# A change to a kernel

A Trainium2 kernel in Tile for eight cores. Each change is traced through the code before it is run; then its result is given, and at the end why.

## The inputs

From the reference program:

~~~python
D_MODEL = 1024
BATCH = 1
SEQ = 512
DEPTH = 1
D_CONV = D_MODEL
CONV_WIDTH = 3
HEAD_DIM = 64
N_HEADS = D_MODEL // HEAD_DIM
N_KV_HEADS = N_HEADS // 8
GROUP = N_HEADS // N_KV_HEADS
WINDOW = 128
BLOCK = 128
N_BUCKETS = 32
MAX_DISTANCE = 128
D_FF = 4 * D_MODEL
EPS = 1e-6
NEG_INF = -1e30
Q_COLS = N_HEADS * HEAD_DIM
KV_COLS = N_KV_HEADS * HEAD_DIM
IN_COLS = 3 * D_CONV + Q_COLS + 2 * KV_COLS + 2 * D_MODEL
SPLITS = (D_CONV, 2 * D_CONV, 3 * D_CONV,
          3 * D_CONV + Q_COLS,
          3 * D_CONV + Q_COLS + KV_COLS,
          3 * D_CONV + Q_COLS + 2 * KV_COLS,
          3 * D_CONV + Q_COLS + 2 * KV_COLS + D_MODEL)
kernel_name = "hybrid_conv_swa_gated_block"
_drawn_inputs = setup_float32
def setup_float32(seed: int = 0) -> dict:
    key = jax.random.key(0)
    ks = jax.random.split(key, 14)
    f32 = jnp.float32
    nrm = lambda k, shape, scale: jax.random.normal(k, shape, f32) * scale
    return {
        "x": nrm(ks[0], (BATCH, SEQ, D_MODEL), 1.0),
        "attn_norm_g": 1.0 + nrm(ks[1], (DEPTH, D_MODEL), 0.05),
        "w_in": nrm(ks[2], (DEPTH, D_MODEL, IN_COLS), D_MODEL ** -0.5),
        "conv_w": nrm(ks[3], (DEPTH, CONV_WIDTH, D_CONV), CONV_WIDTH ** -0.5),
        "w_conv_out": nrm(ks[4], (DEPTH, D_CONV, D_MODEL), D_CONV ** -0.5),
        "attn_sinks": nrm(ks[5], (DEPTH, N_HEADS), 0.5),
        "rel_bias": nrm(ks[6], (N_BUCKETS, N_HEADS), 0.5),
        "w_attn_out": nrm(ks[7], (DEPTH, Q_COLS, D_MODEL), Q_COLS ** -0.5),
        "w_o": nrm(ks[8], (DEPTH, D_MODEL, D_MODEL), D_MODEL ** -0.5),
        "mlp_norm_g": 1.0 + nrm(ks[9], (DEPTH, D_MODEL), 0.05),
        "w_up": nrm(ks[10], (DEPTH, D_MODEL, D_FF), D_MODEL ** -0.5),
        "w_down": nrm(ks[11], (DEPTH, D_FF, D_MODEL), D_FF ** -0.5),
        "final_norm_g": 1.0 + nrm(ks[12], (D_MODEL,), 0.05),
    }
def setup_float32(seed=0):
    import zlib
    import numpy as np
    out = dict(_drawn_inputs(seed))
    spreads = {}
    factors = {'attn_sinks': 8.0}
    for name, (base, spread) in spreads.items():
        noise = np.random.default_rng([zlib.crc32(name.encode()), seed]).standard_normal(out[name].shape)
        drawn = base * np.exp(spread * noise) if base else spread * noise
        out[name] = __import__('jax').numpy.asarray(drawn.astype(out[name].dtype))
    for name, factor in factors.items():
        out[name] = (out[name] * factor).astype(out[name].dtype)
    return out
def setup_inputs():
    return {k: jnp.asarray(v).astype(jnp.bfloat16) for k, v in setup_float32(0).items()}
~~~

## The kernel

This version passes the check below.

~~~python
import numpy as np
import ml_dtypes
import concourse.bass as bass
from concourse import mybir
BF = mybir.dt.bfloat16
F32 = mybir.dt.float32
ACT = mybir.ActivationFunctionType
ALU = mybir.AluOpType
EIGHT = ("core_a", "core_b", "hbm")
EPS = 1e-6
D = 1024
ORDER = """
sqD sqA sd dg CT TA cTE TB tA0 BP tA2 Xh0 CW tA3 warm1456 bpE cwE tA1 tab0 Xh1 Xh2 Xh3 brv TR snk g2h Qa0 KVa0
snkP KVa1 xlE KVb0 L_cbr Qb0 L_wux Qa1 Qc0 Qb1 KVc0 Qd0 KVd0 L_wuc KVb1 qA0 Qc1 BQ0 BQ1 kE0 KVc1 bqE1 KVd1
L_fold bqE0 VT1 S0 L_wga S1 kE1 VT0 vE1 Qd1 MX10 vE0 UX1 qA1 MX11 EX10 L_wco UX0 MX01 uxE1 EX11 MX00 L_wub
EX01 NR10 UC0 NR11 EX00 NR01 uxE0 L_wo NR00 PT10 PT01 S2 pe0 pE01 PT00 S3 pE10 L_wao PT11 UC1 pE00 pE11 c10
MX31 L_wgc AV0 c20 AV1 EX31 UB0 MX20 aE0 aE1 c30 Xa0 MX21 GA0 zE0 EX21 MX30 Xz0 UB1 Xq H_wup0 EX20 NR21 gaE0
pe1 EX30 GC0 NR31 c11 L_wup0 NR30 YA0 NR20 gcE0 c21 YC0 yaE0 PT31 PT21 ycE0 GC1 pE31 pE21 mx0 c31 Xm0 VT2 VT3
WR0 PT30 vE2 vE3 PT20 zE1 gcE1 GA1 pE30 Xz1 pE20 AV2 AV3 aE2 WO0 aE3 Xa1 gaE1 x1A0 YC1 Xx0 H_wup1 tab warm1080
ycE1 L_wup1 YA1 x1D0 Xo0 H_wdn0 U01 L_wdn0 yaE1 U00 rA01 mx1 L_wdn1 rD01 U02 rA00 xp0 rD00 U03 Xm1 H_sel rA02
rD02 XR0 rA03 L_sel xrA0 WR1 rD03 FN0 L_gf D0001 v0 D0000 xrD0 dE0001 D0010 dE0000 D0011 dE0010 WO1 dE0011
Xr000 Xr001 FR001 D0111 x1A1 FR000 FS000 Xx1 x1D1 dE0111 FS001 uA000 D0110 Xo1 uA001 FE00 w000 FF00 w001 D0101
sd00 fin001 D0100 fin000 dE0110 Xf00 xp1 U111 dE0101 Xr011 dE0100 U100 Xr010 FR010 U131 out00 U121 rA111 XR1
U110 rA121 rD111 xrA1 rD121 FS010 rA131 rA100 FN1 rD131 U120 uA010 rD100 rA110 w010 FR011 U130 rA120 v1 rD110
FS011 rD120 rA130 U101 xrD1 uA011 rD130 FE01 rA101 FF01 D1000 sd01 rD101 D1011 fin010 dE1000 D1010 w011 dE1011
fin011 D1001 Xf01 D1101 dE1010 dE1001 D1100 Xr101 dE1101 Xr100 D1110 dE1100 D1111 Xr110 dE1110 out01 FR100
FS100 dE1111 Xr111 FR101 FS101 uA100 Xs111 FR110 FS110 uA101 w100 FE10 uA110 FF10 w101 FR111 FS111 sd10 FT111
w110 FE11 fin101 warm566 fin100 uA111 Xf10 FF11 w111 sd11 fin111 fin110 Xf11 out10 Xf11b out11 out11b
""".split()
def input_shard_spec():
    return {
        "x": (None, EIGHT, None),
        "conv_w": (None, None, EIGHT),
        "w_conv_out": (None, None, EIGHT),
        "w_attn_out": (None, None, EIGHT),
        "w_o": (None, None, EIGHT),
        "w_up": (None, None, EIGHT),
        "w_down": (None, EIGHT, None),
        "mlp_norm_g": (None, EIGHT),
        "attn_sinks": (None, EIGHT),
        "rel_bias": (None, EIGHT),
    }
def _bucket(dist):
    n = np.maximum(dist, 0)
    ratio = np.log(np.maximum(n, 16).astype(np.float32) / 16) / np.log(128 / 16)
    large = np.minimum(16 + (ratio * 16).astype(np.int32), 31)
    return np.where(n < 16, n, large).astype(np.int32)
def _consts():
    bf = ml_dtypes.bfloat16
    cb = np.zeros((128, 384), np.float32)
    sel = np.zeros((128, 4, 192), np.float32)
    cb[:, 0:128] = np.eye(128)
    cb[:, 128:256] = np.eye(128)[::-1]
    cb[:, 256:384] = 2.0 * np.eye(128)
    for q in range(4):
        for a in range(128):
            sel[a, q, 64 + 4 * (a % 16) + q] = 1.0
    fold = np.zeros((128, 128), np.float32)
    for a in range(128):
        fold[a, a - a % 4 : a - a % 4 + 4] = 1.0
    oh = np.zeros((33, 384), np.float32)
    for m in range(384):
        dist = 255 - m
        if 0 <= dist < 128:
            oh[int(_bucket(np.array(dist))), m] = 1.0
        else:
            oh[32, m] = -1e30
    return cb.astype(bf), sel.astype(bf), fold, oh.astype(bf)
def kernel(tc, ins, outs):
    nc = tc.nc
    out = outs[0]
    G = [list(range(8))]
    cb_np, sel_np, fold_np, oh_np = _consts()
    cb_d = nc.inline_tensor(cb_np, name="cst_bf")
    sel_d = nc.inline_tensor(sel_np, name="cst_sel")
    fold_d = nc.inline_tensor(fold_np, name="cst_fold")
    oh_d = nc.inline_tensor(oh_np, name="cst_oh")
    from contextlib import ExitStack
    with ExitStack() as es:
        P = es.enter_context(tc.sbuf_pool(name="sb", bufs=1))
        PS = es.enter_context(tc.psum_pool(name="ps", bufs=7))
        PW = es.enter_context(tc.psum_pool(name="psw", bufs=1))
        def sb(shape, dt, name):
            return P.tile(shape, dt, name=name)
        def psum(shape, name):
            return PS.tile(shape, F32, name=name, tag="b")
        xs = sb([64, 1024], BF, "xs")
        cb = sb([128, 384], BF, "cb")
        sel = sb([128, 4, 192], BF, "sel")
        fold = sb([128, 128], F32, "fold")
        oh = sb([33, 384], BF, "oh")
        rb = sb([33, 2], BF, "rb")
        rows = sb([8, 128], BF, "rows")
        cwr = sb([3, 128], BF, "cwr")
        g2c = sb([128, 1], BF, "g2c")
        sink = sb([128, 2], BF, "sink")
        gf = sb([128, 256], BF, "gf")
        wkv = sb([128, 8, 128], BF, "wkv")
        wq, wub, wuc, wux, wgc, wga = [sb([128, 8, 128], BF, n) for n in ("wq", "wub", "wuc", "wux", "wgc", "wga")]
        wco, wao, wo = [sb([128, 8, 128], BF, n) for n in ("wco", "wao", "wo")]
        wup = sb([128, 8, 512], BF, "wup")
        wdn = sb([128, 4, 1024], BF, "wdn")
        hl = [sb([128, 128], BF, f"hl{n}") for n in range(4)]
        hg = [sb([128, 8, 128], BF, f"hg{n}") for n in range(4)]
        xl = sb([128, 512], BF, "xl")
        xr = sb([128, 8, 64], BF, "xr")
        zT = [sb([128, 256], BF, f"zT{j}") for j in range(2)]
        zg = [sb([128, 8, 256], BF, f"zg{j}") for j in range(2)]
        aT = [sb([128, 256], BF, f"aT{j}") for j in range(2)]
        ag = [sb([128, 8, 256], BF, f"ag{j}") for j in range(2)]
        mT = [sb([128, 256], BF, f"mT{j}") for j in range(2)]
        mg = [sb([128, 8, 256], BF, f"mg{j}") for j in range(2)]
        x1T = [sb([128, 256], BF, f"x1T{j}") for j in range(2)]
        x1s = [sb([128, 256], BF, f"x1s{j}") for j in range(2)]
        x1g = [sb([128, 8, 256], BF, f"x1g{j}") for j in range(2)]
        x1o = [sb([128, 8, 2, 16], BF, f"x1o{j}") for j in range(2)]
        part = [[[sb([128, 512], BF, f"part{j}{i}{h}") for h in range(2)] for i in range(2)] for j in range(2)]
        recv = [[[sb([128, 512], BF, f"recv{j}{i}{h}") for h in range(2)] for i in range(2)] for j in range(2)]
        fin = [[sb([128, 256], BF, f"fin{j}{i}") for i in range(2)] for j in range(2)]
        fing = [[sb([128, 8, 256], BF, f"fing{j}{i}") for i in range(2)] for j in range(2)]
        fing2 = sb([128, 8, 256], BF, "fing2")
        part2 = [sb([128, 256], BF, f"part2{c}") for c in range(2)]
        recv2 = [sb([128, 256], BF, f"recv2{c}") for c in range(2)]
        flat = lambda a: [t for b in a for t in (flat(b) if isinstance(b, list) else [b])]
        shared = hg + [xr] + zg + ag + mg + x1g + x1o + flat(recv) + flat(fing) + [fing2] + recv2
        cc = es.enter_context(tc.collective(replica_groups=G, shared_outs=[t[:] for t in shared], sems=29))
        sems = iter(cc.sems)
        es.enter_context(tc.manual_schedule())
        def bcast(dst, src, **kw):
            s = next(sems)
            inc = cc.remote_dma_broadcast_einops(dst[:], src[:], remote_sem=s, **kw)
            cc.wait_inc(s, inc, acquire=[dst[:]])
        AGP = dict(repeat="R (p k) f -> S (R p) k f", sizes=dict(k=8))
        win = ins["w_in"][0].rearrange("(k p) c -> p k c", p=128)
        SP, AC, PE, DV, PO = nc.sync, nc.scalar, nc.tensor, nc.vector, nc.gpsimd
        SP.dma_start(out=xs[:], in_=ins["x"][0])
        AC.dma_start(out=cb[:, 0:128], in_=cb_d[:, 0:128])
        AC.dma_start(out=oh[:], in_=oh_d[:, :])
        AC.dma_start(out=rb[0:32, :], in_=ins["rel_bias"][:, :])
        pid = SP.partition_id()
        kv = pid // 4
        PO.memset(rb[32:33, :], 1.0)
        PO.dma_start(out=rows[:], in_=ins["attn_norm_g"][0].rearrange("(k p) -> k p", p=128))
        PO.dma_start(out=cwr[:], in_=ins["conv_w"][0])
        PO.dma_start(out=g2c[:], in_=ins["mlp_norm_g"].rearrange("o p -> p o"))
        PO.dma_start(out=sink[:], in_=ins["attn_sinks"][0:1, :].to_broadcast([128, 2]))
        SP.dma_start(out=wkv[:, :, 0:64], in_=win[:, :, bass.ds(kv * 64 + 4096, 64)])
        SP.dma_start(out=wkv[:, :, 64:128], in_=win[:, :, bass.ds(kv * 64 + 4224, 64)])
        SP.dma_start(out=wq[:], in_=win[:, :, bass.ds(pid * 128 + 3072, 128)])
        ident = cb[:, 0:128]
        flip = cb[:, 128:256]
        ident2 = cb[:, 256:384]
        epst = sb([128, 1], F32, "epst")
        dmy = sb([128, 1], F32, "dmy")
        DV.memset(epst[:], EPS)
        AC.activation(out=dmy[:], in_=epst[:], func=ACT.Abs_reciprocal_sqrt)
        wm = sb([128, 512], BF, "wm")
        DV.memset(wm[:], 0.0)
        wps = PW.tile([128, 512], F32, name="wps")
        def warm(cols):
            while cols > 0:
                c = min(cols, 512)
                PE.matmul(wps[:, 0:c], lhsT=wm[:, 0:128], rhs=wm[:, 0:c], start=True, stop=True)
                cols -= c
        warm(8 * 512 + 256)
        qT = sb([128, 2, 512], BF, "qT")
        vt = sb([128, 4, 192], BF, "vt")
        DV.memset(qT[64:128, :, :], 0.0)
        DV.memset(vt[:], 0.0)
        pe = sb([128, 514], F32, "pe")
        PO.memset(pe[:, 0:2], 0.0)
        op, ps = {}, {}
        def stage(name):
            def deco(f):
                op[name] = f
                return f
            return deco
        junkA, junkD = [sb([128, 768], BF, f"junk{n}") for n in "AD"]
        junkF = sb([128, 256], F32, "junkF")
        kT = sb([128, 512], BF, "kT")
        sT = [[sb([128, 257], F32, f"sT{b}{h}") for h in range(2)] for b in range(4)]
        bias = [sb([128, 256], F32, f"bias{h}") for h in range(2)]
        sinkf = sb([128, 2], F32, "sinkf")
        brow = sb([2, 384], BF, "brow")
        brev = sb([128, 2, 256], BF, "brev")
        g1 = sb([128, 8], F32, "g1")
        cw = sb([128, 3], F32, "cw")
        g2h = sb([128, 1], F32, "g2h")
        def load(name, dst, src, first=None):
            @stage("L_" + name)
            def _():
                SP.dma_start(out=dst, in_=src)
            @stage("H_" + name)
            def _():
                PO.memset(first if first is not None else dst[:, 0, 0:1], 0.0)
        wcol = lambda o: win[:, :, bass.ds(pid * 128 + o, 128)]
        wupv = ins["w_up"][0].rearrange("(k p) c -> p k c", p=128)
        wdnv = ins["w_down"][0].rearrange("(k p) c -> p k c", p=128)
        load("cbr", cb[:, 128:], cb_d[:, 128:], first=cb[:, 128:129])
        load("wuc", wuc[:], wcol(1024))
        load("wux", wux[:], wcol(2048))
        load("wub", wub[:], wcol(0))
        load("wga", wga[:], wcol(5376))
        load("wgc", wgc[:], wcol(4352))
        load("wao", wao[:], ins["w_attn_out"][0].rearrange("(p k) c -> p k c", p=128))
        load("wco", wco[:], ins["w_conv_out"][0].rearrange("(p k) c -> p k c", p=128))
        load("wo", wo[:], ins["w_o"][0].rearrange("(p k) c -> p k c", p=128))
        load("fold", fold[:], fold_d[:, :], first=fold[:, 0:1])
        load("sel", sel[:], sel_d[:, :, :])
        load("gf", gf[:], ins["final_norm_g"].rearrange("(q f) -> q f", q=4).unsqueeze(0).to_broadcast([32, 4, 256]), first=gf[:, 0:1])
        load("wup0", wup[:, :, 0:256], wupv[:, :, 0:256], first=wup[:, 0, 0:1])
        load("wup1", wup[:, :, 256:512], wupv[:, :, 256:512], first=wup[:, 0, 256:257])
        load("wdn0", wdn[:, 0:2], wdnv[:, 0:2], first=wdn[:, 0, 0:1])
        load("wdn1", wdn[:, 2:4], wdnv[:, 2:4], first=wdn[:, 2, 0:1])
        @stage("BP")
        def _():
            ps["bp"] = psum([128, 512], "bp")
            PE.matmul(ps["bp"][0:2, 0:384], lhsT=rb[:, :], rhs=oh[:, :], start=True, stop=True)
        @stage("CT")
        def _():
            ps["cT"] = psum([128, 8], "cT_ps")
            PE.matmul(ps["cT"][:], lhsT=rows[:], rhs=cb[0:8, 0:8], start=True, stop=True)
        @stage("CW")
        def _():
            ps["cw"] = psum([128, 3], "cw_ps")
            PE.matmul(ps["cw"][:], lhsT=cwr[:], rhs=cb[0:3, 0:3], start=True, stop=True)
        @stage("cwE")
        def _():
            DV.tensor_copy(out=cw[:], in_=ps["cw"][:])
        @stage("bpE")
        def _():
            AC.copy(out=brow[:], in_=ps["bp"][0:2, 0:384])
        @stage("brv")
        def _():
            for h in range(2):
                a = brow[h : h + 1, :]
                if h == 1:
                    PO.memset(cb[:, 128:129], 0.0)
                PO.dma_start(out=brev[:, h, :], in_=bass.AP(a.tensor, a.offset, [[a.ap[0][0], 1], [1, 128], [1, 256]]))
        @stage("cTE")
        def _():
            DV.tensor_copy(out=g1[:], in_=ps["cT"][:])
        def bq(h):
            @stage(f"BQ{h}")
            def _():
                ps["bq", h] = psum([128, 256], "bq")
                PE.matmul(ps["bq", h][:], lhsT=flip, rhs=brev[:, h, :], start=True, stop=True)
            @stage(f"bqE{h}")
            def _():
                if h == 0:
                    AC.copy(out=bias[h][:], in_=ps["bq", h][:])
                else:
                    DV.tensor_copy(out=bias[h][:], in_=ps["bq", h][:])
        bq(0)
        bq(1)
        @stage("snk")
        def _():
            DV.tensor_copy(out=sinkf[:], in_=sink[:])
        @stage("snkP")
        def _():
            for b in range(4):
                for h in range(2):
                    PO.tensor_copy(out=sT[b][h][:, 256:257], in_=sink[:, h : h + 1])
        sa, sc, rs = [sb([64, 1], F32, n) for n in ("sa", "sc", "rs")]
        dg = sb([64, 64], BF, "dg")
        @stage("sqA")
        def _():
            AC.activation(out=junkA[0:64, 0:256], in_=xs[:, 0:256], func=ACT.Square, accum_out=sa[:])
        @stage("sqD")
        def _():
            DV.tensor_tensor_reduce(out=junkD[0:64, :], in0=xs[:, 256:], in1=xs[:, 256:], scale=1.0 / D, scalar=EPS, op0=ALU.mult, op1=ALU.add, accum_out=sc[:])
        @stage("sd")
        def _():
            AC.activation(out=rs[:], in_=sa[:], func=ACT.Abs_reciprocal_sqrt, scale=1.0 / D, bias=sc[:])
        @stage("dg")
        def _():
            DV.tensor_scalar(out=dg[:], in0=ident[0:64, 0:64], scalar1=rs[:], scalar2=None, op0=ALU.mult)
        def T(n):
            p = ps["T", n] = psum([128, 4, 64], f"tp{n}")
            for k in range(4):
                kk = 4 * n + k
                PE.matmul(p[:, k, :], lhsT=xs[:, kk * 128 : (kk + 1) * 128], rhs=dg[:], start=True, stop=True)
        op["TA"] = lambda: T(0)
        op["TB"] = lambda: T(1)
        def evac(c):
            src = lambda: ps["T", c // 2][:, 2 * (c % 2) : 2 * (c % 2) + 2, :]
            @stage(f"tA{c}")
            def _():
                if c < 2:
                    DV.tensor_tensor(out=hl[c][:].rearrange("p (k t) -> p k t", k=2), in0=src(), in1=g1[:, 2 * c : 2 * c + 2].unsqueeze(2).to_broadcast([128, 2, 64]), op=ALU.mult)
                else:
                    for k in range(2):
                        AC.activation(out=hl[c][:, 64 * k : 64 * k + 64], in_=src()[:, k, :], func=ACT.Copy, scale=g1[:, 2 * c + k : 2 * c + k + 1])
            op[f"Xh{c}"] = lambda: bcast(hg[c], hl[c], repeat="R p f -> S p R f")
        for c in range(4):
            evac(c)
        @stage("TR")
        def _():
            ps["TR"] = psum([128, 8, 64], "tr")
            for k in range(8):
                PE.matmul(ps["TR"][:, k, :], lhsT=xs[:, k * 128 : (k + 1) * 128], rhs=ident[0:64, 0:64], start=True, stop=True)
        @stage("xlE")
        def _():
            AC.copy(out=xl[:].rearrange("p (k t) -> p k t", k=8), in_=ps["TR"][:])
        op["Xq"] = lambda: bcast(xr, xl, rearrange="R p (S t) -> S p R t")
        def hx(k, j):
            return hg[k // 2][:].rearrange("p r (k t) -> p r k t", k=2)[:, 4 * j : 4 * j + 4, k % 2, :]
        def qkv(j):
            t = slice(256 * j, 256 * j + 256)
            def proj(n, w):
                def part(c):
                    @stage(f"{n}{'abcd'[c]}{j}")
                    def _():
                        if c == 0:
                            ps[n, j] = psum([128, 256], "kp" if n == "KV" else "qp")
                        for k in range(2 * c, 2 * c + 2):
                            PE.matmul(ps[n, j][:], lhsT=w[:, k, :], rhs=hx(k, j), start=k == 0, stop=k == 7)
                for c in range(4):
                    part(c)
            proj("KV", wkv)
            proj("Q", wq)
            @stage(f"kE{j}")
            def _():
                AC.copy(out=kT[:, t], in_=ps["KV", j][:])
            @stage(f"qA{j}")
            def _():
                for h in range(2):
                    AC.mul(out=qT[0:64, h, t], in_=ps["Q", j][64 * h : 64 * h + 64, :], mul=0.125)
        qkv(0)
        qkv(1)
        def block(b):
            t = slice(128 * b, 128 * b + 128)
            l = 0 if b > 0 else 128
            k0 = l // 128
            @stage(f"VT{b}")
            def _():
                p = ps["V", b] = psum([128, 64], "vp")
                PE.matmul(p[:], lhsT=kT[:, t], rhs=ident[:, 64:128], start=True, stop=True)
            @stage(f"vE{b}")
            def _():
                AC.copy(out=vt[:, b, 64:128], in_=ps["V", b][:])
            @stage(f"S{b}")
            def _():
                p = ps["S", b] = psum([128, 2, 256], "s")
                for h in range(2):
                    PE.matmul(p[:, h, l:], lhsT=qT[:, h, t], rhs=kT[:, 128 * (b - 1) + l : 128 * b + 128], start=True, stop=True)
            mx, nm, sm, rc = [[sb([128, 1], F32, f"{n}{b}{h}") for h in range(2)] for n in ("mx", "nm", "sm", "rc")]
            p_ = [sb([128, 257], BF, f"p{b}{h}") for h in range(2)]
            dgs = [sb([128, 128], BF, f"dgs{b}{h}") for h in range(2)]
            pT = [sb([128, 2, 128], BF, f"pT{b}{h}") for h in range(2)]
            def soft(h):
                @stage(f"MX{b}{h}")
                def _():
                    DV.tensor_tensor_reduce(out=sT[b][h][:, l:256], in0=ps["S", b][:, h, l:], in1=bias[h][:, l:], scale=1.0, scalar=sinkf[:, h : h + 1], op0=ALU.add, op1=ALU.max, accum_out=mx[h][:])
                    DV.tensor_scalar(out=nm[h][:], in0=mx[h][:], scalar1=-1.0, scalar2=None, op0=ALU.mult)
                @stage(f"EX{b}{h}")
                def _():
                    AC.activation(out=p_[h][:, l:], in_=sT[b][h][:, l:], func=ACT.Exp, bias=nm[h][:], accum_out=sm[h][:])
            soft(0)
            soft(1)
            def attn(h):
                @stage(f"NR{b}{h}")
                def _():
                    DV.reciprocal(out=rc[h][:], in_=sm[h][:])
                    DV.tensor_scalar(out=dgs[h][:], in0=ident, scalar1=rc[h][:], scalar2=None, op0=ALU.mult)
                @stage(f"PT{b}{h}")
                def _():
                    p = ps["PT", b, h] = psum([128, 2, 128], "pt")
                    for kt in range(k0, 2):
                        PE.matmul(p[:, kt, :], lhsT=p_[h][:, 128 * kt : 128 * kt + 128], rhs=dgs[h][:], start=True, stop=True)
                @stage(f"pE{b}{h}")
                def _():
                    (DV.tensor_copy if h == 0 else AC.copy)(out=pT[h][:, k0:, :], in_=ps["PT", b, h][:, k0:, :])
            attn(0)
            attn(1)
            @stage(f"AV{b}")
            def _():
                p = ps["AV", b] = psum([128, 128], "av")
                for h in range(2):
                    for kt in range(k0, 2):
                        PE.matmul(p[:], lhsT=vt[:, b - 1 + kt, 64 - 64 * h : 192 - 64 * h], rhs=pT[h][:, kt, :], start=h == 0 and kt == k0, stop=h == 1 and kt == 1)
            @stage(f"aE{b}")
            def _():
                AC.copy(out=aT[b // 2][:, 128 * (b % 2) : 128 * (b % 2) + 128], in_=ps["AV", b][:])
        for b in range(4):
            block(b)
        first = {f"{j}{i}": int(ORDER.index(f"uA{j}{i}1") < ORDER.index(f"uA{j}{i}0")) for j in range(2) for i in range(2)}
        def half(j):
            t = slice(256 * j, 256 * j + 256)
            def proj(name, w):
                @stage(f"{name}{j}")
                def _():
                    p = ps[name, j] = psum([128, 256], "pj")
                    for k in range(8):
                        PE.matmul(p[:], lhsT=w[:, k, :], rhs=hx(k, j), start=k == 0, stop=k == 7)
            op[f"Xa{j}"] = lambda: bcast(ag[j], aT[j], **AGP)
            proj("UC", wuc)
            proj("UX", wux)
            proj("UB", wub)
            ux = sb([128, 256], F32, f"ux{j}")
            t1 = sb([128, 256], F32, f"t1{j}")
            o = 256 * j
            @stage(f"uxE{j}")
            def _():
                AC.copy(out=ux[:], in_=ps["UX", j][:])
            @stage(f"pe{j}")
            def _():
                DV.tensor_tensor(out=pe[:, o + 2 : o + 258], in0=ps["UC", j][:], in1=ux[:], op=ALU.mult)
            @stage(f"c1{j}")
            def _():
                DV.tensor_scalar(out=t1[:], in0=pe[:, o + 2 : o + 258], scalar1=cw[:, 2:3], scalar2=None, op0=ALU.mult)
            @stage(f"c2{j}")
            def _():
                DV.scalar_tensor_tensor(out=t1[:], in0=pe[:, o + 1 : o + 257], scalar=cw[:, 1:2], in1=t1[:], op0=ALU.mult, op1=ALU.add)
            @stage(f"c3{j}")
            def _():
                DV.scalar_tensor_tensor(out=t1[:], in0=pe[:, o : o + 256], scalar=cw[:, 0:1], in1=t1[:], op0=ALU.mult, op1=ALU.add)
            @stage(f"zE{j}")
            def _():
                DV.tensor_tensor(out=zT[j][:], in0=ps["UB", j][:], in1=t1[:], op=ALU.mult)
            op[f"Xz{j}"] = lambda: bcast(zg[j], zT[j], **AGP)
            gt = [sb([128, 256], F32, f"gt{n}{j}") for n in range(2)]
            proj("GC", wgc)
            proj("GA", wga)
            @stage(f"gcE{j}")
            def _():
                AC.activation(out=gt[0][:], in_=ps["GC", j][:], func=ACT.Tanh, scale=0.5)
            @stage(f"gaE{j}")
            def _():
                AC.activation(out=gt[1][:], in_=ps["GA", j][:], func=ACT.Tanh, scale=0.5)
            m1, m2 = [sb([128, 256], F32, f"m{n}{j}") for n in (1, 2)]
            @stage(f"YA{j}")
            def _():
                p = ps["YA", j] = psum([128, 256], "ya")
                for k in range(8):
                    PE.matmul(p[:], lhsT=wao[:, k, :], rhs=ag[j][:, k, :], start=k == 0, stop=k == 7)
            @stage(f"yaE{j}")
            def _():
                DV.scalar_tensor_tensor(out=m2[:], in0=gt[1][:], scalar=1.0, in1=ps["YA", j][:], op0=ALU.add, op1=ALU.mult)
            @stage(f"YC{j}")
            def _():
                p = ps["YC", j] = psum([128, 256], "yc")
                for k in range(8):
                    PE.matmul(p[:], lhsT=wco[:, k, :], rhs=zg[j][:, k, :], start=k == 0, stop=k == 7)
            @stage(f"ycE{j}")
            def _():
                DV.scalar_tensor_tensor(out=m1[:], in0=gt[0][:], scalar=1.0, in1=ps["YC", j][:], op0=ALU.add, op1=ALU.mult)
            @stage(f"mx{j}")
            def _():
                DV.tensor_tensor(out=mT[j][:], in0=m1[:], in1=m2[:], op=ALU.add)
            op[f"Xm{j}"] = lambda: bcast(mg[j], mT[j], **AGP)
            @stage(f"WR{j}")
            def _():
                p = ps["WO", j] = psum([128, 256], "o")
                PE.matmul(p[:], lhsT=ident2, rhs=xr[:, 4 * j : 4 * j + 4, :], start=True, stop=False)
            @stage(f"WO{j}")
            def _():
                p = ps["WO", j]
                for k in range(8):
                    PE.matmul(p[:], lhsT=wo[:, k, :], rhs=mg[j][:, k, :], start=False, stop=k == 7)
            perm = lambda a: a[:].rearrange("p (i s t) -> p s i t", i=2, s=8)
            nat = lambda a: a[:].rearrange("p (s i t) -> p s i t", i=2, s=8)
            @stage(f"x1A{j}")
            def _():
                AC.activation(out=perm(x1s[j]), in_=nat(ps["WO", j]), func=ACT.Copy, scale=g2h[:])
            @stage(f"x1D{j}")
            def _():
                DV.tensor_scalar(out=perm(x1T[j]), in0=nat(ps["WO", j]), scalar1=0.5, scalar2=None, op0=ALU.mult)
            op[f"Xx{j}"] = lambda: bcast(x1g[j], x1s[j], repeat="R p f -> S p R f")
            op[f"Xo{j}"] = lambda: bcast(x1o[j], x1T[j], rearrange="R p (i S t) -> S p R i t", sizes=dict(i=2))
            ff = sb([128, 4, 256], BF, f"ff{j}")
            def up(m, i):
                n = f"{j}{m}" if i is None else f"{j}{m}{i}"
                tt = slice(0, 256) if i is None else slice(128 * i, 128 * i + 128)
                w = tt.stop - tt.start
                r = sb([128, w], F32, f"r{n}")
                @stage(f"U{n}")
                def _():
                    p = ps["U", j, m, i] = psum([128, w], "up")
                    for k in range(8):
                        PE.matmul(p[:], lhsT=wup[:, k, 128 * m : 128 * m + 128], rhs=x1g[j][:, k, tt], start=k == 0, stop=k == 7)
                @stage(f"rA{n}")
                def _():
                    AC.activation(out=r[:], in_=ps["U", j, m, i][:], func=ACT.Relu)
                @stage(f"rD{n}")
                def _():
                    DV.tensor_tensor(out=ff[:, m, tt], in0=ps["U", j, m, i][:], in1=r[:], op=ALU.mult)
            for m in range(4):
                for i in (None,) if j == 0 else (0, 1):
                    up(m, i)
            wdh = wdn[:].rearrange("p m (q h c) -> p m h q c", q=4, h=2)
            def down(i, h):
                def piece(c):
                    @stage(f"D{j}{i}{h}{c}")
                    def _():
                        p = ps["D", j, i, h, c] = psum([128, 256], "dn")
                        for m in range(4):
                            PE.matmul(p[:], lhsT=ff[:, m, 128 * i : 128 * i + 128], rhs=wdh[:, m, h, 2 * c : 2 * c + 2], start=m == 0, stop=m == 3)
                    @stage(f"dE{j}{i}{h}{c}")
                    def _():
                        dst = part2[c][:] if j and i and h else part[j][i][h][:, 256 * c : 256 * c + 256]
                        (DV.tensor_copy if c == 0 else AC.copy)(out=dst, in_=ps["D", j, i, h, c][:])
                piece(0)
                piece(1)
                RS = dict(rearrange="R (S t) d -> S (R t) d")
                if j and i and h:
                    op["Xr111"] = lambda: bcast(recv2[0], part2[0], **RS)
                    op["Xs111"] = lambda: bcast(recv2[1], part2[1], **RS)
                else:
                    op[f"Xr{j}{i}{h}"] = lambda: bcast(recv[j][i][h], part[j][i][h], **RS)
            for i in range(2):
                for h in range(2):
                    down(i, h)
            x1p = sb([128, 2, 128], BF, f"x1p{j}")
            x1r = sb([128, 256], BF, f"x1r{j}")
            s2 = sb([128, 1], F32, f"s2{j}")
            v = sb([128, 1], F32, f"v{j}")
            ve = sb([128, 1], F32, f"ve{j}")
            @stage(f"xp{j}")
            def _():
                for i in range(2):
                    src = x1o[j][:, :, i, :].rearrange("p (q h) t -> p h t q", h=2)
                    PO.tensor_copy(out=x1p[:, :, 64 * i : 64 * i + 64].rearrange("p h (t q) -> p h t q", q=4), in_=src)
            @stage(f"XR{j}")
            def _():
                p = ps["XR", j] = psum([128, 256], "xr")
                for h in range(2):
                    PE.matmul(p[:, 128 * h : 128 * h + 128], lhsT=x1p[:, h, :], rhs=ident, start=True, stop=True)
            @stage(f"xrA{j}")
            def _():
                AC.activation(out=junkF[:], in_=ps["XR", j][:], func=ACT.Square, accum_out=s2[:])
            @stage(f"FN{j}")
            def _():
                ps["FN", j] = psum([128, 1], "fn")
                PE.matmul(ps["FN", j][:], lhsT=fold[:], rhs=s2[:], start=True, stop=True)
            @stage(f"v{j}")
            def _():
                DV.tensor_scalar(out=v[:], in0=ps["FN", j][:], scalar1=1.0 / D, scalar2=EPS, op0=ALU.mult, op1=ALU.add)
                DV.tensor_scalar(out=ve[:], in0=v[:], scalar1=v[:], scalar2=EPS, op0=ALU.mult, op1=ALU.mult)
            @stage(f"xrD{j}")
            def _():
                DV.tensor_scalar(out=x1r[:], in0=ps["XR", j][:], scalar1=v[:], scalar2=None, op0=ALU.mult)
            def tail(i):
                c = f"{j}{i}"
                rows_i = slice(64 * i, 64 * i + 64)
                s3 = [sb([128, 1], F32, f"s3{c}{h}") for h in range(2)]
                sd = sb([128, 1], F32, f"sd{c}")
                wf = sb([128, 256], F32, f"wf{c}")
                def part_sum(h):
                    hs = slice(128 * h, 128 * h + 128)
                    @stage(f"FR{c}{h}")
                    def _():
                        p = ps["FS", j, i, h] = psum([128, 128], "fs")
                        PE.matmul(p[:], lhsT=ident, rhs=x1r[:, hs], start=True, stop=False)
                    def fs(qs, src):
                        for q in qs:
                            PE.matmul(ps["FS", j, i, h][:], lhsT=sel[:, q, 64 - 64 * i : 192 - 64 * i], rhs=src(q), start=False, stop=q == 3)
                    if j and i and h:
                        pick = lambda q: recv2[q // 2][:, 128 * (q % 2) : 128 * (q % 2) + 128]
                        op["FS111"] = lambda: fs((0, 1), pick)
                        op["FT111"] = lambda: fs((2, 3), pick)
                    else:
                        op[f"FS{c}{h}"] = lambda: fs(range(4), lambda q: recv[j][i][h][:, 128 * q : 128 * q + 128])
                    @stage(f"uA{c}{h}")
                    def _():
                        AC.activation(out=junkF[:, hs], in_=ps["FS", j, i, h][:], func=ACT.Square, accum_out=s3[h][:])
                    @stage(f"w{c}{h}")
                    def _():
                        DV.tensor_tensor(out=wf[rows_i, hs], in0=ps["FS", j, i, h][rows_i, :], in1=gf[rows_i, hs], op=ALU.mult)
                    @stage(f"fin{c}{h}")
                    def _():
                        if h == 0:
                            DV.tensor_scalar(out=fin[j][i][rows_i, hs], in0=wf[rows_i, hs], scalar1=sd[rows_i, :], scalar2=None, op0=ALU.mult)
                        else:
                            AC.activation(out=fin[j][i][rows_i, hs], in_=wf[rows_i, hs], func=ACT.Copy, scale=sd[rows_i, :])
                part_sum(0)
                part_sum(1)
                @stage(f"FE{c}")
                def _():
                    ps["FF", j, i] = psum([128, 1], "ff")
                    PE.matmul(ps["FF", j, i][:], lhsT=fold[:], rhs=s3[first[c]][:], start=True, stop=False)
                @stage(f"FF{c}")
                def _():
                    PE.matmul(ps["FF", j, i][:], lhsT=fold[:], rhs=s3[1 - first[c]][:], start=False, stop=True)
                @stage(f"sd{c}")
                def _():
                    AC.activation(out=sd[:], in_=ps["FF", j, i][:], func=ACT.Abs_reciprocal_sqrt, scale=1.0 / D, bias=ve[:])
                o = out[0, 256 * j : 256 * j + 256, :].rearrange("(s i t) (q f) -> i t q s f", s=8, i=2, q=4)[i].rearrange("t q s f -> (t q) s f")
                last = c == "11"
                def send(n, rr, eng):
                    g = fing[j][i] if not n else fing2
                    @stage(f"Xf{c}{n}")
                    def _():
                        bcast(g[rr], fin[j][i][rr], repeat="R p f -> S p R f")
                    @stage(f"out{c}{n}")
                    def _():
                        eng.dma_start(out=o[rr.start - 64 * i : rr.stop - 64 * i], in_=g[rr])
                if last:
                    send("", slice(64, 96), SP)
                    send("b", slice(96, 128), AC)
                else:
                    send("", rows_i, PO if c == "01" else SP)
            for i in range(2):
                tail(i)
        for j in range(2):
            half(j)
        @stage("tab0")
        def _():
            AC.activation(out=dmy[:], in_=epst[:], func=ACT.Exp)
        @stage("tab")
        def _():
            AC.activation(out=dmy[:], in_=epst[:], func=ACT.Abs_reciprocal_sqrt)
        @stage("g2h")
        def _():
            DV.tensor_scalar(out=g2h[:], in0=g2c[:], scalar1=0.5, scalar2=None, op0=ALU.mult)
        for name in ORDER:
            if name.startswith("warm"):
                warm(int(name[4:]))
            else:
                op.pop(name)()
        for name in op:
            assert name.startswith("H_"), name
~~~

## The check

Each version is built for the chip and then run in the instruction-level simulator with its race detector on. The run must end, and the outputs must be finite and agree with the reference within bounds. A version can fail by a data race, a semaphore race, a deadlock, NaN or inf, wrong values, a read of memory that it has not written, or a refusal by the build. The simulator fills memory that was never written with NaN and refuses most reads of bytes that still belong to an earlier tile. Tile gives a tile its slot at its first write; tiles of one tag take their slots in the order in which the code first writes them, while other ready work may be reordered; a deadlock over slots is found when the kernel is built.

## Change 1, to the kernel above

~~~diff
--- before.py
+++ after.py
@@ -10,22 +10,22 @@
 EPS = 1e-6
 D = 1024
 ORDER = """
-sqD sqA sd dg CT TA cTE TB tA0 BP tA2 Xh0 CW tA3 warm1456 bpE cwE tA1 tab0 Xh1 Xh2 Xh3 brv TR snk g2h Qa0 KVa0
-snkP KVa1 xlE KVb0 L_cbr Qb0 L_wux Qa1 Qc0 Qb1 KVc0 Qd0 KVd0 L_wuc KVb1 qA0 Qc1 BQ0 BQ1 kE0 KVc1 bqE1 KVd1
-L_fold bqE0 VT1 S0 L_wga S1 kE1 VT0 vE1 Qd1 MX10 vE0 UX1 qA1 MX11 EX10 L_wco UX0 MX01 uxE1 EX11 MX00 L_wub
-EX01 NR10 UC0 NR11 EX00 NR01 uxE0 L_wo NR00 PT10 PT01 S2 pe0 pE01 PT00 S3 pE10 L_wao PT11 UC1 pE00 pE11 c10
-MX31 L_wgc AV0 c20 AV1 EX31 UB0 MX20 aE0 aE1 c30 Xa0 MX21 GA0 zE0 EX21 MX30 Xz0 UB1 Xq H_wup0 EX20 NR21 gaE0
-pe1 EX30 GC0 NR31 c11 L_wup0 NR30 YA0 NR20 gcE0 c21 YC0 yaE0 PT31 PT21 ycE0 GC1 pE31 pE21 mx0 c31 Xm0 VT2 VT3
-WR0 PT30 vE2 vE3 PT20 zE1 gcE1 GA1 pE30 Xz1 pE20 AV2 AV3 aE2 WO0 aE3 Xa1 gaE1 x1A0 YC1 Xx0 H_wup1 tab warm1080
-ycE1 L_wup1 YA1 x1D0 Xo0 H_wdn0 U01 L_wdn0 yaE1 U00 rA01 mx1 L_wdn1 rD01 U02 rA00 xp0 rD00 U03 Xm1 H_sel rA02
-rD02 XR0 rA03 L_sel xrA0 WR1 rD03 FN0 L_gf D0001 v0 D0000 xrD0 dE0001 D0010 dE0000 D0011 dE0010 WO1 dE0011
-Xr000 Xr001 FR001 D0111 x1A1 FR000 FS000 Xx1 x1D1 dE0111 FS001 uA000 D0110 Xo1 uA001 FE00 w000 FF00 w001 D0101
-sd00 fin001 D0100 fin000 dE0110 Xf00 xp1 U111 dE0101 Xr011 dE0100 U100 Xr010 FR010 U131 out00 U121 rA111 XR1
-U110 rA121 rD111 xrA1 rD121 FS010 rA131 rA100 FN1 rD131 U120 uA010 rD100 rA110 w010 FR011 U130 rA120 v1 rD110
-FS011 rD120 rA130 U101 xrD1 uA011 rD130 FE01 rA101 FF01 D1000 sd01 rD101 D1011 fin010 dE1000 D1010 w011 dE1011
-fin011 D1001 Xf01 D1101 dE1010 dE1001 D1100 Xr101 dE1101 Xr100 D1110 dE1100 D1111 Xr110 dE1110 out01 FR100
-FS100 dE1111 Xr111 FR101 FS101 uA100 Xs111 FR110 FS110 uA101 w100 FE10 uA110 FF10 w101 FR111 FS111 sd10 FT111
-w110 FE11 fin101 warm566 fin100 uA111 Xf10 FF11 w111 sd11 fin111 fin110 Xf11 out10 Xf11b out11 out11b
+sqD sqA sd dg CT TA cTE TB tA0 CW BP tA1 Xh0 cwE warm2090 Xh1 bpE tA3 tA2 tab0 snk g2h Xh2 Xh3 brv TR Qa0 KVa0
+L_cbr Qb0 snkP xlE KVb0 L_wuc KVa1 KVc0 Qc0 Qa1 Qd0 L_wux KVd0 Qb1 qA0 KVb1 BQ0 kE0 BQ1 KVc1 bqE0 bqE1 KVd1
+L_wub VT0 S1 kE1 S0 vE0 VT1 Qc1 MX10 UC0 MX01 EX10 L_wo MX11 vE1 Qd1 VT2 L_wao UX0 NR10 EX01 MX00 EX11 L_wco
+NR01 vE2 PT10 EX00 UC1 NR11 uxE0 L_wga NR00 qA1 pE10 PT11 VT3 PT01 PT00 UB0 pE11 vE3 pe0 L_wgc pE01 pE00 c10
+S2 c20 AV0 AV1 aE0 c30 UX1 aE1 MX20 Xa0 zE0 GA0 EX20 MX21 Xz0 Xq H_wup0 NR20 EX21 S3 GC0 MX31 gaE0 uxE1 NR21
+EX31 L_wup0 PT20 MX30 YA0 gcE0 pE20 EX30 NR31 PT21 YC0 pe1 L_wup1 yaE0 c11 pE21 NR30 PT31 UB1 ycE0 c21 mx0 AV2
+c31 PT30 Xm0 GA1 aE2 pE30 pE31 zE1 Xz1 AV3 gaE1 WR0 GC1 aE3 Xa1 WO0 warm639 x1A0 gcE1 YC1 Xx0 x1D0 tab YA1 Xo0
+H_wdn0 L_wdn0 ycE1 yaE1 U03 xp0 mx1 Xm1 H_wdn1 U02 L_wdn1 rA03 U01 rA02 rD03 L_sel U00 rD02 L_gf L_fold rA01
+WR1 WO1 rA00 rD01 rD00 XR0 D0001 x1A1 xrA0 D0010 Xx1 x1D1 dE0001 D0000 Xo1 FN0 D0011 dE0000 dE0010 Xr000 D0111
+v0 dE0011 xrD0 D0110 Xr001 xp1 FR001 D0100 dE0110 dE0111 FR000 FS000 dE0100 FS001 XR1 D0101 uA000 uA001 xrA1
+Xr011 FE00 w001 FF00 dE0101 U130 sd00 w000 Xr010 FR010 U110 rA130 fin000 fin001 U120 rD130 rA110 Xf00 U100
+rA120 U121 rA100 rD110 FS010 rD120 out00 rA121 rD100 FR011 FS011 uA010 D1010 rD121 uA011 w010 D1011 w011
+dE1010 FE01 dE1011 FF01 U131 sd01 Xr101 U111 fin011 rA131 fin010 U101 rD131 Xf01 rA111 D1001 rA101 D1000 rD111
+dE1001 rD101 FN1 D1100 dE1000 v1 Xr100 D1101 dE1100 D1111 dE1101 xrD1 D1110 Xr110 out01 FR100 FS100 dE1110
+FR101 dE1111 FS101 uA100 Xr111 FR110 FS110 Xs111 uA101 w100 FR111 FE10 uA110 FF10 w101 FS111 sd10 w110 FT111
+fin100 uA111 fin101 FE11 FF11 Xf10 w111 sd11 fin111 fin110 Xf11 Xf11b out10 out11 out11b
 """.split()
 def input_shard_spec():
     return {
@@ -563,13 +563,17 @@
                         op[f"FS{c}{h}"] = lambda: fs(range(4), lambda q: recv[j][i][h][:, 128 * q : 128 * q + 128])
                     @stage(f"uA{c}{h}")
                     def _():
-                        AC.activation(out=junkF[:, hs], in_=ps["FS", j, i, h][:], func=ACT.Square, accum_out=s3[h][:])
+                        if h == 0:
+                            fs0 = ps["FS", j, i, h]
+                            DV.tensor_tensor_reduce(out=junkD[:, 0:128], in0=fs0[:], in1=fs0[:], scale=1.0, scalar=0.0, op0=ALU.mult, op1=ALU.add, accum_out=s3[h][:])
+                        else:
+                            AC.activation(out=junkF[:, hs], in_=ps["FS", j, i, h][:], func=ACT.Square, accum_out=s3[h][:])
                     @stage(f"w{c}{h}")
                     def _():
                         DV.tensor_tensor(out=wf[rows_i, hs], in0=ps["FS", j, i, h][rows_i, :], in1=gf[rows_i, hs], op=ALU.mult)
                     @stage(f"fin{c}{h}")
                     def _():
-                        if h == 0:
+                        if h == 0 or c != "11":
                             DV.tensor_scalar(out=fin[j][i][rows_i, hs], in0=wf[rows_i, hs], scalar1=sd[rows_i, :], scalar2=None, op0=ALU.mult)
                         else:
                             AC.activation(out=fin[j][i][rows_i, hs], in_=wf[rows_i, hs], func=ACT.Copy, scale=sd[rows_i, :])
~~~

### Trace

1. The diff, hunk by hunk.
- Hunk 1 rewrites `ORDER`. It changes the first-write order of PSUM tag "b" (pool `ps`, `bufs=7`), the queue order on every engine, and the order in which `next(sems)` hands out the 29 semaphores. `H_wup1` and `H_sel` leave, `H_wdn1` enters, the warm stages change, `L_fold` moves much later, and `L_wup1` moves earlier.
- Hunk 2, first part: stage `uA{c}0` moves from ScalarE to VectorE as `tensor_tensor_reduce`, with `in0=fs0[:]`, `in1=fs0[:]`, `out=junkD[:, 0:128]` and `accum_out=s3[0]`.
- Hunk 2, second part: `fin{c}1` moves from ScalarE to VectorE for c = 00, 01 and 10. It touches `wf`, `sd` and `fin[j][i]`.

2. Do the `ps[...]` lookups and SBUF producers precede their readers in the early part of the new order?
- `CT` precedes `cTE`, which precedes `tA0`. `TB` precedes `tA3` and `tA2`. `CW` precedes `cwE`, and `BP` precedes `bpE`, which precedes `brv`.
- `tA0` precedes `Xh0`, `tA1` precedes `Xh1`, and `tA3 tA2` precede `Xh2 Xh3`. All four broadcasts come before `Qa0`.
- `brv` holds `PO.memset(cb[:, 128:129], 0.0)`. If this ran after the load it would zero a column of `flip`. The order is `brv TR Qa0 KVa0 L_cbr`, so the load overwrites it, and `BQ0` follows `L_cbr`.
- `S1` reads `kT[:, 0:256]` and `qT[:, h, 128:256]`, written by `kE0` and `qA0`, both earlier. `S2` reads `kT[:, 128:384]` and `qT[:, h, 256:384]`; `kE1` and `qA1` precede it. `VT2` and `VT3` follow `kE1`.
- `AV1` needs `vE0`, `vE1`, `pE10` and `pE11`. `AV2` needs `pE20`, `pE21` and `vE2`. `AV3` needs `pE30`, `pE31` and `vE3`. All of these are earlier.

3. Weight loads against first use. Each pair is load then reader: `L_wuc`/`UC0`, `L_wux`/`UX0`, `L_wub`/`UB0`, `L_wga`/`GA0`, `L_wgc`/`GC0`, `L_wao`/`YA0`, `L_wco`/`YC0`, `L_wo`/`WO0`. `L_wup0` and `L_wup1` precede `U03`, which reads columns 384:512. `L_wdn0` and `L_wdn1` precede `D0001`.
`L_fold` stands before `rA01` and its first reader is `FN0`, later. `L_sel` precedes `FS000`, and `L_gf` precedes `w001`. `H_wdn1` writes `wdn[:, 2, 0:1]` two names before `L_wdn1`, which overwrites it. The unused `H_` stages satisfy the closing assert.

4. The convolution halo. `c31` reads `pe[:, 256:512]`: columns 256:258 come from `pe0` and the rest from `pe1`, both earlier. `Xq` follows `xlE` and precedes `WR0`.
In the tail, `D1010` reads `ff[:, m, 0:128]`, written by `rD130`, `rD110`, `rD120` and `rD100`, all before it. `D1100` needs `rD121`, `rD131`, `rD111` and `rD101`, the last of which stands two names ahead. `FR100` needs `xrD1`, and `sd10` needs `ve` from `v1`; both are met.

5. Semaphore count: Xh 4, Xq 1, Xa/Xz/Xm/Xx/Xo 10, Xr 8 plus Xs111 1, Xf 5. The sum is 29, equal to `sems=29`, and each `bcast` takes its own semaphore.

6. Do more than 7 PSUM tiles live at once?
- Early: after `BP` the live set is TA, TB, cw and bp, which is 4.
- At `BQ1`: TR was freed by `xlE` and Q0 by `qA0`, KV0 by `kE0`. Live are KV1, Q1, bq0 and bq1. At `BQ0` the count was KV0, KV1, Q1, bq0.
- After `VT1`: Q1, S1, S0, V1. `UC0` makes 5; `MX11` and `vE1` free two; `VT2` and `UX0` give Q1, S0, UC0, V2, UX0. `MX00` and `vE2` free two, then `PT10` and `UC1` give Q1, UC0, UX0, PT10, UC1.
- `uxE0`, `qA1` and `pE10` leave UC0 and UC1. `PT11 VT3 PT01 PT00 UB0` bring the count to 7. `pE11 vE3 pe0 pE01 pE00` free five before `S2` allocates, so no eighth tile is asked for.
- At `GC0`: UC1, UX1, GA0, S3, GC0, which is 5.
- At `D0111`: FN0, XR0, D0011, D0111. At `U100`: FS010, U120, U100.
The peak found is 7 of 7, and no slot cycle appears.

7. The moved `fin` stage. `DV.tensor_scalar(out=fin[j][i][rows_i, hs], in0=wf[rows_i, hs], scalar1=sd[rows_i, :])` has an fp32 SBUF input and an fp32 pointer scalar, both starting at partition 64·i. The order is `w001`, `sd00`, `fin001`, then `Xf00`; `w011`, `sd01`, `fin011`, then `Xf01`; `w101`, `sd10`, `fin101`, then `Xf10`. Every byte is written before its read and the value is the same product.

8. The new `uA{c}0`, output side. `junkD` is `[128, 768]` bf16, so `[:, 0:128]` is in bounds. It is only written, and the earlier writer `sqD` sits on the same engine. `s3[0]` is `[128, 1]` fp32, read by `FE` or `FF` afterwards. `first[c]` is 0 for all four c in the new order, so `FE` reads `s3[0]`, and `uA000` precedes `FE00`. `FR000` with `start=True` and `lhsT=ident` writes all 128 partitions of the tile before the read.

9. The new `uA{c}0`, input side. Is each operand legal for VectorE? `fs0 = ps["FS", j, i, h]` was made by `psum([128, 128], "fs")`, that is `PS.tile(...)` in the PSUM pool. Both `in0=fs0[:]` and `in1=fs0[:]` are therefore tensor inputs in PSUM.
The Trainium skill, page "PSUM — Partial Sum Buffer", states that a VectorE instruction can take only one tensor input from PSUM, and that with two the chip sees zeros for the second and raises no error. The exceptions it lists are pointer scalars and the match-value pairs. `in1` here is a full `[128, 128]` stream in a `tensor_tensor_reduce`, so neither exception covers it.
Every other two-input VectorE instruction in the kernel has one side in SBUF: `MX` pairs `ps["S", b]` with `bias`, and `rD` pairs `ps["U", ...]` with `r`. The operand pair is not allowed by the hardware rule, in four instructions: `uA000`, `uA010`, `uA100`, `uA110`.

10. What follows if such an instruction executes? `s3[0]` becomes the sum of x·0, which is 0. `FF` then holds only the h = 1 half of the sum of squares, so `sd` is about √2 too large and every output is off by roughly 41 %, finite throughout. The builder's operand check is not printed, and the Trainium skill does not say at which stage this pair is rejected.

11. Weighing. The reorder shows no read before a write, 29 semaphores for 29 broadcasts, and a PSUM peak of exactly 7. The one fault found is the double PSUM input of step 9, which is fixed in the instruction's operands and holds on every schedule. It is a static breach of a hardware operand rule, present when `uA000` is traced, and the build comes before any simulation. The forecast is a refusal by the build; wrong values from a zero second input rank second.

Verdict before the run: the build refuses it (chance of passing: 7 in 100).

### Result

The version was refused by the build.

~~~text
AssertionError: custom_op TENSOR_TENSOR_REDUCE: in0 and in1 are both PSUM; copy one to SBUF first
~~~

## Trying a fix

Step 9 found it: the message's TENSOR_TENSOR_REDUCE is stage `uA{c}0`, whose `in0=fs0[:]` and `in1=fs0[:]` are one PSUM tile. The repair must supply one operand from SBUF; an fp32 copy made on VectorE keeps the move off ScalarE. No other printed instruction repeats the slip.

~~~diff
--- before.py
+++ after.py
@@ -178,4 +178,5 @@
         junkA, junkD = [sb([128, 768], BF, f"junk{n}") for n in "AD"]
         junkF = sb([128, 256], F32, "junkF")
+        fsc = sb([128, 128], F32, "fsc")
         kT = sb([128, 512], BF, "kT")
         sT = [[sb([128, 257], F32, f"sT{b}{h}") for h in range(2)] for b in range(4)]
@@ -566,5 +567,6 @@
                         if h == 0:
                             fs0 = ps["FS", j, i, h]
-                            DV.tensor_tensor_reduce(out=junkD[:, 0:128], in0=fs0[:], in1=fs0[:], scale=1.0, scalar=0.0, op0=ALU.mult, op1=ALU.add, accum_out=s3[h][:])
+                            DV.tensor_copy(out=fsc[:], in_=fs0[:])
+                            DV.tensor_tensor_reduce(out=junkD[:, 0:128], in0=fs0[:], in1=fsc[:], scale=1.0, scalar=0.0, op0=ALU.mult, op1=ALU.add, accum_out=s3[h][:])
                         else:
                             AC.activation(out=junkF[:, hs], in_=ps["FS", j, i, h][:], func=ACT.Square, accum_out=s3[h][:])
~~~

The reduce now pairs PSUM with SBUF, as the accepted `MX` stages do, and the fp32 copy keeps the squares exact. `fsc` adds 512 bytes per partition and no PSUM tile; only VectorE touches it, and Tile orders its uses. `XR1` stays live until `xrD1`, yet the tail count stays at 6 or below of 7. The remaining risk is a fault in the new `ORDER` that the refusal hid, such as a race or a slot cycle. Chance of passing: 86 in 100.

The patched version passed the check.

The run confirms the cure: the check, race detector included, passes with `fsc` as the SBUF operand and the new `ORDER` in place. The patched version was not run on a chip. The move off ScalarE stays whole; the patch adds one VectorE instruction to each `uA{c}0`, and `fsc` is one tile that the four stages share. No other printed place needs mending. The hunks passed together, so none was proven alone.

## Why change 1 failed

The deciding rule, on the Trainium skill's page "PSUM — Partial Sum Buffer", is one PSUM tensor input at most per VectorE instruction; naming the same tile twice does not lift it. Before the change, `AC.activation(... func=ACT.Square ...)` protected this line: it squares the tile through a single input. The two-input VectorE lines that read PSUM, such as `MX`, `rD` and `w`, kept their other side in SBUF.

On a chip. The build refuses this version, so no program exists and nothing reaches a chip.

The trace in hindsight. Step 9 decided it, by the right cause. Step 10 left open where the pair is rejected, as the builder's check is not printed; the message settles that the build does it. Its figure of 41 % is not run.

False steps:

- Step 6: "At `U100`: FS010, U120, U100". `U110` is also live, since `rD110` comes after `U100`, and so is `XR1`, which `xrD1` reads much later: five tiles, still under 7. At `D0111`, `D0110` is not yet allocated and the four listed hold.

The refused run stopped in the build and tested neither the slots and semaphores nor, beyond the `ps[...]` lookups traced by then, the order checks of steps 2 to 6. The patched version keeps the same `ORDER` and passed, which bears out their conclusion that the reorder brings no fault, though not each count.

To carry over. When a square or product of a matmul result moves from ScalarE to a two-input VectorE instruction, trace `in0` and `in1` back to their pools: at most one tensor input may be a PSUM tile, even when both name the same tile.
